# A change to a kernel

A Trainium2 kernel in raw Bass. Each change is traced through the code before it is run; then its result is given, and at the end why.

## The inputs

From the reference program:

~~~python
D_MODEL = 1024
BATCH = 1
SEQ = 1024
DEPTH = 1
DEC_BATCH = 8
DEC_SEQ = 1
PAST_LEN = 8192
PAGE_SIZE = 128
MIX_WIDTH = D_MODEL
LRU_WIDTH = (3 * MIX_WIDTH) // 8
LRU_HEADS = 6
LRU_HEAD_DIM = LRU_WIDTH // LRU_HEADS
CONV_WIDTH = 4
LRU_C = 8.0
MLSTM_WIDTH = (3 * MIX_WIDTH) // 8
MLSTM_HEADS = 4
MLSTM_HEAD_DIM = MLSTM_WIDTH // MLSTM_HEADS
MLSTM_CHUNK = 128
POOL_WIDTH = MIX_WIDTH - LRU_WIDTH - MLSTM_WIDTH
POOL_WINDOWS = (2, 4, 8, 16)
POOL_GROUPS = 4
POOL_GROUP_DIM = POOL_WIDTH // POOL_GROUPS
POOL_BUF = 15
D_FF = 4 * D_MODEL
EPS = 1e-6
IN_COLS = 2 * LRU_WIDTH + 4 * MLSTM_WIDTH + 2 * MLSTM_HEADS + POOL_WIDTH
kernel_name = "hybrid_rglru_mlstm_pool_decode_step"
~~~

The reference program's inputs, by name, type and shape:

~~~text
x_prompt: float32 [1, 1024, 1024]
x_sample: float32 [8, 1, 1024]
state_lru_h: float32 [1, 8, 384]
state_lru_conv: float32 [1, 8, 3, 384]
state_mlstm_C: float32 [1, 8, 4, 96, 96]
state_mlstm_n: float32 [1, 8, 4, 96]
state_mlstm_m: float32 [1, 8, 4]
state_pool: float32 [1, 8, 15, 256]
c_prompt: float32 [1, 1024]
c_sample: float32 [8, 1024]
norm1_g: float32 [1, 1024]
norm2_g: float32 [1, 1024]
w_ada: float32 [1, 1024, 6144]
b_ada: float32 [1, 6144]
w_in: float32 [1, 1024, 2568]
conv_w: float32 [1, 4, 384]
conv_b: float32 [1, 384]
lru_wa: float32 [1, 6, 64, 64]
lru_ba: float32 [1, 6, 64]
lru_wx: float32 [1, 6, 64, 64]
lru_bx: float32 [1, 6, 64]
lru_lam: float32 [1, 384]
mlstm_bi: float32 [1, 4]
mlstm_bf: float32 [1, 4]
mlstm_norm_g: float32 [1, 4, 96]
pool_w: float32 [1, 4, 64, 64]
pool_scale: float32 [1, 4, 64]
w_out: float32 [1, 1024, 1024]
w_ff1: float32 [1, 1024, 4096]
w_ff2: float32 [1, 4096, 1024]
final_g: float32 [1024]
~~~

## The kernel

This version passes the check below. Parts that the changes do not touch are left out, as marked.

~~~python
from contextlib import ExitStack
import numpy as np
import concourse.bass as bass
from concourse import mybir
ALU = mybir.AluOpType
ACT = mybir.ActivationFunctionType
AX_X = mybir.AxisListType.X
F32 = mybir.dt.float32
F32R = mybir.dt.float32r
P = 128
D = 1024
SEQ = 1024
DEC = 8
TOK = SEQ + DEC
CH = TOK // 3
NCH = 3
LAST = CH - DEC
KT = D // P
LRU_T = 3
ML_T = 3
POOL_T = 2
HEADS, HD = 4, 96
HV = HD + 1
CONV = 4
WINS = (2, 4, 8, 16)
HALVES = ((0, 64), (64, 128))
PBUF = 15
EPS = 1e-6
LC = 128
NLC = SEQ // LC
ROWS = HEADS * (NLC + 1)
VCOLS = HEADS * HD + 2 * HEADS
FF_BLOCKS = 4
NADA = 6 * KT
AH = KT // 2
NPAIR = NADA // 2
ADA_START = (0, 4, 1, 5, 2, 6, 3, 7)
ADA_FIRST = 2 * len(ADA_START)
N_MIX = 2 * LRU_T + 3 * ML_T + POOL_T
N_KQO = LRU_T + 3 * ML_T
N_OUT = KT
N_FF = FF_BLOCKS * 2 * KT
N_UNITS = N_MIX + N_OUT + N_FF
RAW = 4
FUS = 4
NEG_BIG = -3.0e38
_COLS = {}
# ... lines 48 to 53 left out
NCOLS = _at
UNIT_KIND = [("k", 0), ("k", 1)] + [("xr", t) for t in range(3)] + [("k", 2)] + [("q", t) for t in range(3)] + \
            [("o", t) for t in range(3)] + [("u", t) for t in range(2)] + [("gr", t) for t in range(3)]
KQO = ("k", "q", "o")
def unit_of(kind, t):
    return UNIT_KIND.index((kind, t))
# ... lines 60 to 68 left out
    def refill(key):
        return ("R", raw_at[key] + RAW)
# ... lines 71 to 89 left out
    after = {6: [("G1",)], 7: [("G2",)], 9: [("G3",)], 10: [("LRUC", 0)], 11: [("G4",)],
             12: [("LRUG", 0)], 13: [("LRUA", 0)], 14: [("LRUM", 0)], 15: [("LRUC", 1)],
             17: [("LRUG", 1)], 18: [("LRUA", 1)], 19: [("LRUM", 1)], 20: [("LRUC", 2)],
             22: [("LRUG", 2)], 23: [("LRUA", 2)], 24: [("LRUM", 2)], 25: [("SMA",)],
             26: [("TS",), ("LD", 0)]}
    o = 3 * N_KQO - 3 * ML_T
    for i, at in enumerate((1, 3, 5, 8, 10, 13, 16, 19)):
# ... lines 97 to 99 left out
    for at, steps in ((0, [("SMK",)]), (2, [("SMB", 0)]), (3, [("SMB", 1)]), (7, [("SMB", 2)]), (8, [("SMB", 3)]),
                      (9, [("LDO", 0)]), (10, [("SMC",), ("Y", 0)]), (12, [("Y", 1), ("POOLV", 0)]),
                      (14, [("YS",)]), (15, [("Y", 2), ("POOLV", 1)]), (16, [("Y", 3)]), (17, [("POOL", 0), ("POOLD",)]), (18, [("POOL", 1), ("Y", 4)]),
                      (19, [("Y", 5)]), (21, [("Y", 6)]), (22, [("Y", 7)])):
# ... lines 104 to 115 left out
AUX = ["X0", "X1", "X2", "X3", "X4"]
# ... lines 117 to 119 left out
    def add(key, bank):
        use[key] = (bank, count[bank])
        count[bank] += 1
# ... lines 123 to 157 left out
    def __init__(self, sem):
        self.sem, self.base, self.off = sem, 0, 0
    @property
    def at(self):
        return self.base + self.off
    def enter(self, i, per):
        self.before, self.per = self.at, per
        self.base, self.off = self.before + i * per, 0
    def leave(self, times):
        assert self.off == self.per, (self.off, self.per)
        self.base, self.off = self.before + times * self.per, 0
def norm_target(c, kt):
    return ("HS", 0, SEQ, DEC) if kt == KT else ("H", kt, c * CH, LAST if c == NCH - 1 else CH)
# ... lines 171 to 184 left out
def build(nc, I, O):
# ... lines 186 to 190 left out
    P_MIX = len(pieces)
    P_NORM = NCH * KT + 1
    P_FF = P_MIX + P_NORM
# ... lines 194 to 196 left out
    ADA_ORDER = [k[1] for k in raw_seq if k[0] == "ADA" and k[2] == 0]
    SHIFTED = KT - 2
    PER = NCH * RAW
    N_SQ = NCH * KT
    U_FF = N_MIX + N_OUT
    U_LAST = U_FF + (FF_BLOCKS - 1) * 2 * KT
    U_MID, P_MID = U_FF + 2 * KT, P_FF + NCH * KT
    P_LAST = P_FF + (FF_BLOCKS - 1) * NCH * KT
    N_LD_S = 1 + 4 + 2 * (4 + 1) + 1
    with ExitStack() as ctx:
        SLOT = TOK * 4
        top = [nc.sbuf_base + (-nc.sbuf_base) % 32]
        def region(size):
            a = top[0]
            top[0] += size + (-size) % 32
            return a
        def at(name, shape, off, dt=F32):
            return nc.alloc_sbuf_tensor_at(name, shape, dt, offset=off)
        def new(name, shape, dt=F32):
            return at(name, shape, region(int(np.prod(shape[1:])) * 4), dt)
        rH = top[0]
        H_hi = new("H_hi", [P, KT, TOK], F32R)
        H_lo = new("H_lo", [P, KT, TOK], F32R)
        rY = region(2 * KT * SLOT)
        Y_hi = at("Y_hi", [P, KT, TOK], rY, F32R)
        Y_lo = at("Y_lo", [P, KT, TOK], rY + KT * SLOT, F32R)
        RAWW = new("RAWW", [P, RAW, KT * P])
        W_hi = new("W_hi", [P, 2, KT * P], F32R)
        W_lo = new("W_lo", [P, 2, KT * P], F32R)
        rX = region(KT * SLOT)
        X = at("X", [P, KT, TOK], rX)
# ... lines 228 to 230 left out
        XR = [at(f"XR{t}", [P, SEQ + CONV - 1], slot[3 + t]) for t in range(3)]
        XC, RG = at("XC", [P, TOK], slot[6]), at("RG", [P, TOK], slot[7])
        IG, AG, TH = at("IG", [P, TOK], slot[11]), at("AG", [P, TOK], slot[12]), at("TH", [P, TOK], slot[13])
        BT, MU = at("BT", [P, TOK], slot[14]), at("MU", [P, TOK], slot[15])
        HS = [at(f"HS{t}", [P, TOK], slot[8 + t]) for t in range(3)]
        PA = [at(f"PA{j}", [P, TOK], slot[1 + j]) for j in range(2)]
        PB = [at(f"PB{j}", [P, TOK], slot[6 + j]) for j in range(2)]
        OUTN = at("OUTN", [P, KT, TOK], rY)
        WV_raw = at("WV_raw", [P, KT, VCOLS], rX)
        WV_lo = at("WV_lo", [P, KT, VCOLS], rX + KT * VCOLS * 4, F32R)
        VS = [at(f"VS{b}", [P, HEADS, HV], rX + 2 * KT * VCOLS * 4 + 1568 * b) for b in range(2)]
        inx_at = [rX]
        def inx(name, shape):
            a, size = inx_at[0], int(np.prod(shape[1:])) * 4
            inx_at[0] += size + (-size) % 32
            assert inx_at[0] <= rX + KT * SLOT, name
            return at(name, shape, a)
        K96 = [inx(f"K96_{b}", [HD, HEADS, LC]) for b in range(2)]
        Q96 = [inx(f"Q96_{b}", [HD, HEADS, LC]) for b in range(2)]
        VB = [inx(f"VB{b}", [P, HEADS, HV]) for b in range(2)]
        NM, EX = inx("NM", [P, HEADS, LC]), inx("EX", [P, HEADS, LC])
        KW, CN = inx("KW", [P, HEADS, HD]), inx("CN", [HD, HEADS, HV])
        T1, NUM = inx("T1", [P, HEADS, HV]), inx("NUM", [P, HEADS, HV])
        HM = [inx(f"HM{b}", [P, HEADS, HD]) for b in range(4)]
        OT = inx("OT", [P, ML_T, LC])
        FU = new("FU", [P, FUS, 3 * LC])
        ST = [new(f"ST{b}", [P, TOK]) for b in range(2)]
        rN = region(14 * LC * 4)
        SQ, SS = at("SQ", [P, 2, CH], rN), at("SS", [P, TOK], rN + 2 * CH * 4)
        GT = at("GT", [P, 2, CH], rN)
        CW = KT * (DEC + 1)
        MOD, CTX = new("MOD", [P, NADA, DEC + 1]), new("CTX", [P, CW + 32 - DEC - 1])
        CTS = at("CTS", [P, CW], rH)
        ADS = new("ADS", [P, 2 * P])
        COLS, IDN, ONE = new("COLS", [P, NCOLS]), new("IDN", [P, P]), new("ONE", [P, P])
        EPT, LS = new("EPT", [P, 1]), new("LS", [P, 6, LRU_T])
        XS, OUTC = new("XS", [P, LRU_T, DEC, CONV]), new("OUTC", [P, LRU_T, CONV - 1])
        OUTL = new("OUTL", [P, LRU_T, DEC + 1])
        SG = inx("SG", [P, 3 * ML_T, DEC])
        BDL = at("BDL", [P, 2 * LRU_T, P], slot[0])
        BDP = new("BDP", [P, POOL_T, P])
        UB, UO, UM = new("UB", [P, POOL_T, DEC, PBUF + 1]), new("UO", [P, POOL_T, PBUF]), new("UM", [P, DEC])
        MASK, T8 = inx("MASK", [P, LC]), new("T8", [P, DEC])
        GTE = inx("GTE", [P, 2 * HEADS, NLC + 1])
# ... lines 275 to 277 left out
        GR = at("GR", [ROWS, 14, LC], rN)
        R_I, R_F, R_T, R_U, R_LN, R_C, R_LF, R_BC, R_A, R_INT, R_M, R_NM, R_W, R_EM = range(14)
        GB, M0, SR = new("GB", [ROWS, 2]), new("M0", [ROWS, DEC]), new("SR", [ROWS, DEC, 4])
        MPC, BM, MP = new("MPC", [ROWS, 1]), new("BM", [1, 2 * ROWS]), new("MP", [1, ROWS])
        COL, DECB = inx("COL", [P, 4, ROWS]), inx("DECB", [HD, ROWS])
        SM4 = new("SM4", [P, 8, HEADS])
        VH = HD // 4
        CS, TC = at("CS", [P, VH, HD], slot[11]), at("TC", [P, VH // 4, HD], slot[11] + VH * HD * 4)
# ... lines 286 to 291 left out
        DB = [ctx.enter_context(nc.psum_tensor(f"D{c}", [P, 512], F32)) for c in range(NCH)]
        XB = {n: ctx.enter_context(nc.psum_tensor(n, [P, 512], F32)) for n in AUX}
        def dram(name, shape):
            return nc.dram_tensor(name, shape, F32).ap()
# ... lines 296 to 299 left out
        def col(name, k=0, n=1, p0=0, p1=P):
            a = _COLS[name][0] + k
            return COLS[p0:p1, a:a + n]
        def heads(ap):
            return ap.rearrange("p (h d) -> p h d", h=HEADS)
        def colh(k, c):
            return COL[:, k, :].rearrange("p (h c) -> p h c", c=NLC + 1)[:, :, c]
        def wide(ap, n):
            return ap.unsqueeze(2).to_broadcast([ap.shape[0], ap.shape[1], n])
        def over(ap, n):
            return ap.unsqueeze(1).to_broadcast([ap.shape[0], n, ap.shape[1]])
        def tile(t, i, a, b):
            if isinstance(i, int):
                return t[:, i, a:b]
            return t[:, bass.ds(i, 1), a:b].rearrange("p a n -> p (a n)")
        def sem(name):
            return ctx.enter_context(nc.semaphore(name))
        d_full = [sem(f"dense{c}_full") for c in range(NCH)]
        d_free = [sem(f"dense{c}_free") for c in range(NCH)]
        x_full = {b: sem(f"{b}_full") for b in AUX}
        x_free = {b: sem(f"{b}_free") for b in AUX}
        raw_in = [sem(f"raw{r}_in") for r in range(RAW)]
        w_hi_ready, w_lo_ready = sem("w_hi_ready"), sem("w_lo_ready")
        full_ready = sem("full_ready")
        hi_ready, lo_ready = sem("hi_ready"), sem("lo_ready")
        sq_ready, ss_done = sem("sq_ready"), sem("ss_done")
# ... lines 326 to 333 left out
        ld_xres = [sem(f"ld_xres{m}") for m in range(KT)]
# ... lines 335 to 354 left out
        fin_ready, out_done = sem("fin_ready"), sem("out_done")
        c_out, s_out = sem("c_out"), sem("s_out")
        def st_count(u, b):
            return sum(v % 2 == b and kind in KQO for v, (kind, _) in enumerate(UNIT_KIND[:u]))
        def raw_wait(e, key):
            n = raw_at[key]
            e.wait_ge(raw_in[n % RAW], 16 * (n // RAW + 1))
            return n % RAW
        def raw_slot(u):
            return raw_at[("W", u)] % RAW
        def load_raw(e, n):
            key = raw_seq[n]
            src = I["WADA"][2 * key[1] + key[2]] if key[0] == "ADA" else I["W"][key[1]]
            e.dma_start(RAWW[:, n % RAW, :], src).then_inc(raw_in[n % RAW], 16)
        def raw_used(e, n):
            key = raw_seq[n]
            if key[0] == "W":
                e.wait_ge(w_lo_ready, key[1] + 1)
            elif key[2]:
                wait_full(e, ("ADA", key[1]))
            else:
                e.wait_ge(ada_half, ADA_ORDER.index(key[1]) + 1)
        def mod_ready(e):
            b, n = use[("ADT", NPAIR - 1)]
            e.wait_ge(x_free[b], n + 1)
        def bank(key):
            return XB[use[key][0]]
        def wait_full(e, key):
            b, n = use[key]
            e.wait_ge(x_full[b], n + 1)
        def free(key):
            return x_free[use[key][0]]
        block = ctx.enter_context(nc.Block())
        @block.sync
        def _(sp):
            x_v = I["x"].rearrange("(k p) t -> p k t", p=P)
            def load_x(c):
                sp.dma_start(X0T[:, :, c * CH:(c + 1) * CH], x_v[:, :, c * CH:(c + 1) * CH]).then_inc(ld_x[c], 16)
            def load_o(c):
                sp.dma_start(OT[:], o_d.rearrange("(j p) t -> p j t", p=P)[:, :, c * LC:(c + 1) * LC]).then_inc(ld_o, 16)
# ... lines 395 to 409 left out
            for s in plan:
# ... lines 411 to 462 left out
                elif k == "SMA":
# ... lines 464 to 467 left out
                    sp.dma_start(sr_d.rearrange("b h k -> h b k"), SR[NLC::NLC + 1, :, :]).then_inc(sr_stored, 16)
                    sp.dma_start(O["m_s"], SR[:]).then_inc(out_done, 16)
                    sp.wait_ge(sr_stored, 16)
                    rows = sr_d.rearrange("b h k -> (b h) k")
# ... lines 472 to 501 left out
            def load_residual(m):
                sp.dma_start(X[:, m, :], I["x"][m * P:(m + 1) * P, :]).then_inc(ld_xres[m], 16)
            wait_full(sp, ("A", NLC - 1))
            wait_full(sp, ("U", NLC - 1))
# ... lines 506 to 512 left out
            for m in range(4, KT):
                load_residual(m)
            sp.dma_start(O["m_p"], MP[:]).then_inc(out_done, 16)
            sp.wait_ge(h_ready, LRU_T)
            sp.dma_start(O["lru"], OUTL[:]).then_inc(out_done, 16)
            sp.dma_start(O["conv_p"], OUTC[:]).then_inc(out_done, 16)
            sp.dma_start(O["conv_s"], XS[:]).then_inc(out_done, 16)
            sp.wait_ge(u_small, POOL_T)
            sp.dma_start(O["pool_p"], UO[:]).then_inc(out_done, 16)
            sp.dma_start(O["pool_s"], UB[:]).then_inc(out_done, 16)
            with sp.Fori(0, (N_OUT + N_FF - RAW) // RAW) as g:
                for j in range(RAW):
                    r = (N_MIX + NADA + j) % RAW
                    sp.wait_ge(w_lo_ready, g * RAW + (N_MIX + j + 1))
                    sp.dma_start(RAWW[:, r, :], I["W"][bass.ds(g * RAW + (N_MIX + RAW + j), 1)].rearrange("a p n -> p (a n)")
                                 ).then_inc(raw_in[r], 16)
            sp.wait_ge(w_lo_ready, N_UNITS - RAW + 1)
            sp.dma_start(RAWW[:, (N_UNITS + NADA) % RAW, :], I["W"][N_UNITS - 1]).then_inc(raw_in[(N_UNITS + NADA) % RAW], 16)
            y_v = O["y"].rearrange("(k p) t -> p k t", p=P)
            for c in range(NCH):
                for kt in range(KT):
                    sp.wait_ge(fin_ready, c * KT + kt + 1)
                    sp.dma_start(y_v[:, kt, c * CH:(c + 1) * CH], OUTN[:, kt, c * CH:(c + 1) * CH]).then_inc(out_done, 16)
            sp.wait_ge(s_out, 32)
            sp.wait_ge(out_done, 16 * (7 + NCH * KT))
        def piece_views(where, f):
            kind, kt, t0, n = where
            hi, lo = (Y_hi, Y_lo) if kind in ("Y", "Y3") else (H_hi, H_lo)
            if kind in ("Y3", "HS"):
                w = ML_T if kind == "Y3" else KT
                return hi[:, kt:kt + w, t0:t0 + n], lo[:, kt:kt + w, t0:t0 + n], \
                    FU[:, f, 0:w * n].rearrange("p (j t) -> p j t", j=w)
            return hi[:, kt, t0:t0 + n], lo[:, kt, t0:t0 + n], FU[:, f, 0:n]
        def views(key):
            return piece_views(target[key], full_at[key] % FUS)
        def norm_pieces(c):
            return range(KT + 1 if c == NCH - 1 else KT)
        def norm2_piece(c, kt):
            n = P_MIX + c * KT + kt
            return n, *piece_views(norm_target(c, kt), n % FUS)
        def norm_done(c):
            return (c + 1) * KT + (c == NCH - 1)
        def u_unit(j):
            return N_MIX - LRU_T - POOL_T + j
        def pool_windows(e, j, link):
            U, A, B = ST[u_unit(j) % 2], PA[j], PB[j]
            def doubled(dst, src, by, p0):
                link(e.tensor_tensor(dst[p0:P, by:SEQ], src[p0:P, by:SEQ], src[p0:P, 0:SEQ - by], ALU.add))
                link(e.tensor_copy(dst[p0:P, 0:by], src[p0:P, 0:by]))
# ... lines 562 to 569 left out
            for (p0, p1), src in zip(HALVES, (A, B)):
                link(e.tensor_tensor(src[p0:p1, 0:PBUF], src[p0:p1, 0:PBUF], col("fix", j * PBUF, PBUF, p0, p1), ALU.mult))
        def steps_of(paired=None):
            out = []
            for p in range(2):
                if p == paired:
                    out += [(2 * p + k % 2, k // 2, k % 3, 2 * p + k // 3) for k in range(6)]
                else:
                    out += [(j, c, c, j) for j in (2 * p, 2 * p + 1) for c in range(NCH)]
            return out
        def next_parts(paired):
            out = {}
            for p in range(2):
                if p or paired != 0:
                    out[6 * p] = (2 * p + 1, NCH - 1, 2 * p - 1)
                out[6 * p + 5 if p == paired else 6 * p + 3] = (2 * p + 2, 1 if p == paired else NCH - 1, 2 * p + (p == paired))
            return out
        WOVEN = ([], [], [], range(0, 3), range(3, 6), range(6, KT))
        FF_SLOT = [(P_FF + q) % FUS for q in range(PER)]
        @block.gpsimd
        def _(pool):
            def w_lo(u, raw, s):
                pool.wait_ge(w_hi_ready, u + 1)
                nc.gpsimd.tensor_tensor(W_lo[:, s, :], RAWW[:, raw, :], W_hi[:, s, :].bitcast(F32),
                                        ALU.subtract).then_inc(w_lo_ready, 1)
            def lo(n, hi_v, lo_v, fu_v):
                pool.wait_ge(hi_ready, n + 1)
                nc.gpsimd.tensor_tensor(lo_v, fu_v, hi_v.bitcast(F32), ALU.subtract).then_inc(lo_ready, 1)
            steps = Rise(pool_step)
            def link(ins):
                steps.off += 1
                ins.then_inc(pool_step, 1)
                pool.wait_ge(pool_step, steps.at)
            def add_square(n, c, s):
                pool.wait_ge(sq_ready, n + (N_SQ + 1))
                nc.gpsimd.tensor_tensor(SS[:, c * CH:(c + 1) * CH], SS[:, c * CH:(c + 1) * CH], SQ[:, s, :],
                                        ALU.add).then_inc(ss_done, 1)
                pool.wait_ge(ss_done, n + 1)
            nc.gpsimd.memset(SS[:], 0.0).then_inc(ss_zero, 1)
            for s in plan:
# ... lines 610 to 617 left out
                elif k in ("Y", "YS"):
                    if k == "Y" and s[1] == 0:
                        pool.wait_ge(s_out, 32)
                    lo(full_at[s], *views(s))
                elif k == "POOL":
                    for c in range(NCH):
                        lo(full_at[(*s, c)], *views((*s, c)))
                elif s == ("POOLV", 0):
                    pool.wait_ge(h_ready, LRU_T)
                    for c in range(NCH):
                        pool.wait_ge(d_free[c], u_unit(0) + 1)
                    pool_windows(nc.gpsimd, 0, link)
                    pool.wait_ge(u_kept, 1)
                    U = ST[u_unit(0) % 2]
                    for e, ((p0, p1), src) in enumerate(zip(HALVES, (PA[0], PB[0]))):
                        link(nc.gpsimd.tensor_scalar(src[p0:p1, 0:SEQ], src[p0:p1, 0:SEQ], col("inv_win", 0, 1, p0, p1), None, ALU.mult))
                        nc.gpsimd.tensor_tensor(U[p0:p1, 0:SEQ], src[p0:p1, 0:SEQ], U[p0:p1, 0:SEQ], ALU.subtract).then_inc(u_diff, 1)
                        pool.wait_ge(u_diff, e + 1)
            def clear():
                nc.gpsimd.memset(SS[:], 0.0).then_inc(ss_zero, 1)
            def units(first, g, hidden=None, piece=None, square=None, paired=None, between=None):
                parts = next_parts(paired)
                for q, (j, c, _, _) in enumerate(steps_of(paired)):
                    if q in parts:
                        v = parts[q][0]
                        w_lo(g * RAW + (first + v), (first + v + NADA) % RAW, (first + v) % 2)
                    if hidden is not None:
                        f = hidden * RAW + j
                        lo(piece + q, tile(Y_hi, f, c * CH, (c + 1) * CH),
                           tile(Y_lo, f, c * CH, (c + 1) * CH), FU[:, FF_SLOT[q], 0:CH])
                    if square is not None:
                        add_square(square + q, c, q % 2)
                    if between is not None and q >= 6:
                        between(q - 6)
            clear()
            pool.wait_ge(ss_zero, 2)
            units(N_MIX, 0, square=0)
            def lows(c, kts):
                for kt in kts:
                    lo(*norm2_piece(c, kt))
            units(N_MIX, 1, square=PER, paired=1, between=lambda k: lows(0, WOVEN[k]))
            w_lo(U_FF + 1, (U_FF + 1 + NADA) % RAW, (U_FF + 1) % 2)
            for c in range(1, NCH):
                lows(c, norm_pieces(c))
            clear()
            pool.wait_ge(ss_zero, 3)
            for g in range(KT // RAW):
                units(U_FF, g, hidden=g, piece=g * PER + P_FF, paired=0 if g == 0 else None)
# ... lines 666 to 677 left out
        def _(act):
            step = Rise(act_step)
            def link(ins):
                step.off += 1
                ins.then_inc(act_step, 1)
                act.wait_ge(act_step, step.at)
            def w_hi(u, raw, s, landed, bank=NCH - 1, uses=None):
                act.wait_ge(raw_in[raw], landed)
                if not (isinstance(u, int) and u < 2):
                    act.wait_ge(d_full[bank], u - 1 if uses is None else uses)
                nc.scalar.activation(W_hi[:, s, :], RAWW[:, raw, :], ACT.Copy).then_inc(w_hi_ready, 1)
            def hi(n, hi_v, fu_v):
                act.wait_ge(full_ready, n + 1)
                nc.scalar.activation(hi_v, fu_v, ACT.Copy).then_inc(hi_ready, 1)
            def hi_key(key):
                h, _, f = views(key)
                hi(full_at[key], h, f)
            def hi_norm(n, hi_v, lo_v, fu_v, shift, kt):
                if kt >= SHIFTED:
                    hi(n, hi_v, fu_v)
                else:
                    act.wait_ge(full_ready, n + 1)
                    nc.scalar.activation(hi_v, fu_v, ACT.Identity, bias=MOD[:, shift + kt, 0:1])
                    nc.scalar.activation(fu_v, fu_v, ACT.Identity, bias=MOD[:, shift + kt, 0:1]).then_inc(hi_ready, 1)
            def root(norm, c):
                wait_full(act, norm)
                nc.scalar.activation(SS[:, c * CH:(c + 1) * CH], bank(norm)[:, 0:CH], ACT.Sqrt, bias=EPT[:], scale=1.0 / D
                                     ).then_inc(free(norm), 1)
            act.wait_ge(ld_c, 16)
            nc.scalar.activation(CTS[:], CTX[:, 0:CW], ACT.Sigmoid).then_inc(sig_c, 1)
# ... lines 708 to 713 left out
            for s in plan:
# ... lines 715 to 742 left out
                elif k == "D":
# ... lines 744 to 766 left out
                    else:
                        q = NCH * t + c
                        back = [("D", N_MIX - LRU_T + (q - 2) // NCH, (q - 2) % NCH)] if q >= 2 else [("N", NCH - 1, KT)]
                        act.wait_ge(full_ready, full_at[back[0]] + 1)
                        nc.scalar.activation(GT[:, q % 2, :], src, ACT.Gelu_apprx_tanh).then_inc(d_free[c], 1)
                        hi_key(s)
                elif k == "LRUG":
# ... lines 774 to 823 left out
            def units(first, g, hidden=None, piece=None, square=None, paired=None, between=None):
                parts = next_parts(paired)
                for q, (j, c, bank, v) in enumerate(steps_of(paired)):
                    if q in parts:
                        w, last, use_of = parts[q]
                        w_hi(g * RAW + (first + w), (first + w + NADA) % RAW, (first + w) % 2,
                             g * 16 + 16 * ((first + w + NADA) // RAW + 1), last, g * RAW + (first + use_of + 1))
                    n = g * RAW + (first + v + 1)
                    if hidden is not None:
                        act.wait_ge(d_full[bank], n)
                        act.wait_ge(full_ready, piece + (q - 1))
                        nc.scalar.activation(GT[:, q % 2, :], DB[bank][:, 0:CH], ACT.Relu).then_inc(d_free[bank], 1)
                        hi(piece + q, tile(Y_hi, hidden * RAW + j, c * CH, (c + 1) * CH), FU[:, FF_SLOT[q], 0:CH])
                    if square is not None:
                        act.wait_ge(d_free[bank], n)
                        if square + q >= 2:
                            act.wait_ge(ss_done, square + (q - 1))
                        nc.scalar.activation(SQ[:, q % 2, :], tile(X, g * RAW + j, c * CH, (c + 1) * CH), ACT.Square).then_inc(sq_ready, 1)
                    if between is not None and q >= 6:
                        between(q - 6)
            units(N_MIX, 0, square=0)
            mod_ready(act)
            def roots(n, k):
                for c in {2: (0,), 4: (1,), 5: (2,)}.get(k, ()):
                    root(("NORM", n, c), c)
            def highs(c, kts):
                for kt in kts:
                    hi_norm(*norm2_piece(c, kt), 3 * KT, kt)
            def after_out(k):
                if k < 5:
                    roots(2, k)
                highs(0, WOVEN[k])
            units(N_MIX, 1, square=PER, paired=1, between=after_out)
            u = U_FF + 1
            w_hi(u, (u + NADA) % RAW, u % 2, 16 * ((u + NADA) // RAW + 1))
            root(("NORM", 2, 2), 2)
            for c in range(1, NCH):
                highs(c, norm_pieces(c))
            for g in range(KT // RAW):
                units(U_FF, g, hidden=g, piece=g * PER + P_FF, paired=0 if g == 0 else None)
            with act.Fori(0, KT // RAW) as g:
# ... lines 865 to 875 left out
        def _(dve):
            step = Rise(dve_step)
            V = nc.vector
            def link(ins):
                step.off += 1
                ins.then_inc(dve_step, 1)
                dve.wait_ge(dve_step, step.at)
            def tell(ins, s, n):
                ins.then_inc(s, 1)
                dve.wait_ge(s, n)
            def slot_free(n):
                if not (isinstance(n, int) and n < FUS):
                    dve.wait_ge(lo_ready, n - (FUS - 1))
                return (n % FUS) if isinstance(n, int) else None
            def put_free(ins, key):
                tell(ins, free(key), use[key][1] + 1)
# ... lines 892 to 898 left out
            def modulation(key):
                j, (bk, n) = 2 * key[1], use[key]
                wait_full(dve, key)
                ps = XB[bk][:, 0:32].rearrange("p (e b) -> p e b", e=2)[:, :, 0:DEC + 1]
                put_free(V.tensor_tensor(MOD[:, j:j + 2, :], ps, wide(col("b_ada", j, 2), DEC + 1), ALU.add), key)
                if j // KT in (1, 4):
                    link(V.scalar_tensor_tensor(out=MOD[:, j:j + 2, :], in0=MOD[:, j:j + 2, :], scalar=1.0,
                                                in1=wide(col("g1" if j < 2 * KT else "g2", j % KT, 2), DEC + 1), op0=ALU.add, op1=ALU.mult))
            def normed(x, c, kt, n, shift, scale):
                f = slot_free(n)
                if kt < KT:
                    _, _, a, w = norm_target(c, kt)
                    one = V.scalar_tensor_tensor(out=FU[:, f, 0:w], in0=x[:, kt, a:a + w], scalar=MOD[:, scale + kt, 0:1],
                                                 in1=SS[:, a:a + w], op0=ALU.mult, op1=ALU.mult)
                    if kt >= SHIFTED:
                        link(one)
                        one = V.tensor_scalar(FU[:, f, 0:w], FU[:, f, 0:w], MOD[:, shift + kt, 0:1], None, ALU.add)
                    one.then_inc(full_ready, 1)
                else:
                    v = FU[:, f, 0:KT * DEC].rearrange("p (k b) -> p k b", k=KT)
                    link(V.tensor_tensor(v, x[:, :, SEQ:], over(SS[:, SEQ:], KT), ALU.mult))
                    link(V.tensor_tensor(v, v, MOD[:, scale:scale + KT, 1:], ALU.mult))
                    V.tensor_tensor(v, v, MOD[:, shift:shift + KT, 1:], ALU.add).then_inc(full_ready, 1)
            def inverse_root(norm, c):
                b, n = use[norm]
                dve.wait_ge(x_free[b], n + 1)
                link(V.reciprocal(SS[:, c * CH:(c + 1) * CH], SS[:, c * CH:(c + 1) * CH]))
# ... lines 926 to 937 left out
            for s in plan:
# ... lines 939 to 1057 left out
                    put_free(V.tensor_tensor(KW[:], heads(bank(("KT", c))[:, 0:HEADS * HD]), wide(colh(1, c), HD), ALU.mult), ("KT", c))
# ... lines 1059 to 1061 left out
                elif k == "AB":
                    c = s[1]
                    A, B = ("A", c), ("B", c)
# ... lines 1065 to 1101 left out
                elif k == "POOLV":
# ... lines 1103 to 1106 left out
                    U = ST[u % 2]
# ... lines 1108 to 1119 left out
                elif k == "POOLD":
                    U = ST[u_unit(1) % 2]
# ... lines 1122 to 1138 left out
                elif k == "SMB":
# ... lines 1140 to 1147 left out
                    VQ = VH // 4
# ... lines 1149 to 1166 left out
                    dve.wait_ge(smc_root, 1)
                    link(V.reciprocal(D32[:, 6:7], D32[:, 5:6]))
                    tell(V.tensor_scalar(H32[:], H32[:], D32[:, 6:7], None, ALU.mult), smc_y, 1)
            def units(first, g, residual=None, hidden=None, piece=None, paired=None, between=None):
                for q, (j, c, bank, v) in enumerate(steps_of(paired)):
                    a, n = c * CH, g * RAW + (first + v + 1)
                    if hidden is not None:
                        dve.wait_ge(d_free[bank], n)
                        slot_free(piece + q)
                        V.tensor_tensor(FU[:, FF_SLOT[q], 0:CH], GT[:, q % 2, :], GT[:, q % 2, :], ALU.mult).then_inc(full_ready, 1)
                        continue
                    gate, tiles = residual
                    m_x, m_g = tiles * RAW + j, tiles * RAW + (gate + j)
                    dve.wait_ge(d_full[bank], n)
                    w = CH
                    if c == NCH - 1:
                        w = LAST
                        link(V.tensor_tensor(T8[:], DB[bank][:, LAST:CH], tile(MOD, m_g, 1, DEC + 1), ALU.mult))
                        link(V.tensor_tensor(tile(X, m_x, SEQ, TOK), tile(X, m_x, SEQ, TOK), T8[:], ALU.add))
                    tell(V.scalar_tensor_tensor(out=tile(X, m_x, a, a + w), in0=DB[bank][:, 0:w], scalar=tile(MOD, m_g, 0, 1),
                                                in1=tile(X, m_x, a, a + w), op0=ALU.mult, op1=ALU.add), d_free[bank], n)
                    if between is not None and q >= 6:
                        between(q - 6)
            mod_ready(dve)
            def pieces2(c, kts):
                for kt in kts:
                    normed(X, c, kt, P_MIX + c * KT + kt, 3 * KT, 4 * KT)
            def after_out(k):
                if k == 2:
                    inverse_root(("NORM", 2, 0), 0)
                pieces2(0, WOVEN[k])
            for g in range(N_OUT // RAW):
                for m in range(g * RAW, (g + 1) * RAW):
                    dve.wait_ge(ld_xres[m], 16)
                units(N_MIX, g, residual=(2 * KT, g), paired=1 if g else None, between=after_out if g else None)
            for c in range(1, NCH):
                inverse_root(("NORM", 2, c), c)
                pieces2(c, norm_pieces(c))
# ... lines 1205 to 1221 left out
            units(U_LAST + KT, 0, residual=(5 * KT, 0))
            def final(c, kts):
                for kt in kts:
                    a, b = c * CH, (c + 1) * CH
                    V.scalar_tensor_tensor(out=OUTN[:, kt, a:b], in0=X[:, kt, a:b], scalar=col("gf", kt), in1=SS[:, a:b],
                                           op0=ALU.mult, op1=ALU.mult).then_inc(fin_ready, 1)
            def after_last(k):
                if k == 2:
                    inverse_root(("NORM", 3, 0), 0)
                final(0, WOVEN[k])
# ... lines 1232 to 1236 left out
        def _(pe):
            T = nc.tensor
            def take(key):
                b, n = use[key]
                if n:
                    pe.wait_ge(x_free[b], n)
                return XB[b]
            def done(ins, key):
                ins.then_inc(x_full[use[key][0]], 1)
            def ada(i, half):
                raw = raw_wait(pe, ("ADA", i, half))
                ps = take(("ADA", i)) if half == 0 else bank(("ADA", i))
                for j in range(AH):
                    k = (AH * half + j) * (DEC + 1)
                    one = T.matmul(ps[32 * j:32 * j + 32, 0:2 * P], CTX[:, k:k + 32], RAWW[:, raw, j * 2 * P:(j + 1) * 2 * P],
                                   start=(half == 0), stop=(half == 1), tile_position=(0, 32 * j))
                if half:
                    done(one, ("ADA", i))
                else:
                    one.then_inc(ada_half, 1)
            def ada_turn(key):
                bk, n = use[("ADA", key[1])]
                pe.wait_ge(x_free[bk], n + 1)
                ps = take(key)
                for e in range(2):
                    one = T.matmul(ps[:, 16 * e:16 * e + DEC + 1], ADS[:, e * P:(e + 1) * P], col("sel", 0, DEC + 1), start=True, stop=True)
                done(one, key)
            def sum_squares(key, c, added, upto):
                pe.wait_ge(added, upto)
                ps = take(key)
                done(T.matmul(ps[:, 0:CH], ONE[:], SS[:, c * CH:(c + 1) * CH], start=True, stop=True), key)
            def dense(s, c, hi, lo, bank):
                for kt in range(KT):
                    w_h, w_l = W_hi[:, s, kt * P:(kt + 1) * P], W_lo[:, s, kt * P:(kt + 1) * P]
                    a, b = c * CH, (c + 1) * CH
                    T.matmul(DB[bank][:, 0:CH], w_h, hi[:, kt, a:b], start=(kt == 0), stop=False)
                    T.matmul(DB[bank][:, 0:CH], w_h, lo[:, kt, a:b], start=False, stop=False)
                    one = T.matmul(DB[bank][:, 0:CH], w_l, hi[:, kt, a:b], start=False, stop=(kt == KT - 1))
                one.then_inc(d_full[bank], 1)
# ... lines 1276 to 1400 left out
                    for c in range(NCH):
                        key = (*s, c)
                        done(T.matmul(take(key)[:, 0:CH], BDP[:, j, :], ST[u % 2][:, c * CH:(c + 1) * CH], start=True, stop=True), key)
            def units(first, g, hi, lo, ready, paired=False, norm=None):
                for k in range(2 * NCH):
                    j, c, bank, v = (k % 2, k // 2, k % 3, k // 3) if paired else (k // 3, k % 3, k % 3, k // 3)
                    if k == 0 or k == (1 if paired else NCH):
                        pe.wait_ge(w_lo_ready, g * 2 + (first + j + 1))
                    pe.wait_ge(lo_ready, ready(c))
                    pe.wait_ge(d_free[bank], g * 2 + (first + v))
                    dense((first + j) % 2, c, hi, lo, bank)
                    if norm is not None and k in (2, 4, 5):
                        n, base = norm
                        done_c = (2, 4, 5).index(k)
                        sum_squares(("NORM", n, done_c), done_c, ss_done, base + NCH * (KT - 2) + 2 * (done_c + 1))
            def ff1(b, u, pairs):
                with pe.Fori(*pairs) as g:
                    units(u, b * KT + g, H_hi, H_lo, lambda c: P_MIX + norm_done(c))
            def ff2(b, u, p, pairs):
                with pe.Fori(*pairs) as g:
                    units(u, b * KT + g, Y_hi, Y_lo, lambda c: b * (2 * PER) + (p + NCH * (KT - 1) + c + 1))
            with pe.Fori(0, N_OUT // 2 - 1) as g:
                units(N_MIX, g, Y_hi, Y_lo, lambda c: P_MIX)
            units(N_MIX, N_OUT // 2 - 1, Y_hi, Y_lo, lambda c: P_MIX, paired=True, norm=(2, 0))
            units(U_FF, 0, H_hi, H_lo, lambda c: P_MIX + norm_done(c), paired=True)
            ff1(0, U_FF, (1, KT // 2))
            ff2(0, U_FF + KT, P_FF, (0, KT // 2))
            with pe.Fori(0, FF_BLOCKS - 2) as b:
                ff1(b, U_MID, (0, KT // 2))
                ff2(b, U_MID + KT, P_MID, (0, KT // 2))
            ff1(0, U_LAST, (0, KT // 2))
            ff2(0, U_LAST + KT, P_LAST, (0, KT // 2 - 1))
            units(U_LAST + KT, KT // 2 - 1, Y_hi, Y_lo, lambda c: P_LAST + NCH * (KT - 1) + c + 1, paired=True, norm=(3, N_SQ))
def kernel(**inputs):
    import concourse.bacc as bacc
    from concourse.bass_utils import run_bass_kernel_spmd
    a = {k: np.ascontiguousarray(v) for k, v in inputs.items()}
    f32 = np.float32
    def units(w):
        k, n = w.shape
        return w.reshape(k // P, P, n // P, P).transpose(2, 1, 0, 3).reshape(n // P, P, (k // P) * P)
    def tiles(v):
        return v.reshape(-1, P).T
    w_in = a["w_in"][0]
# ... lines 1445 to 1452 left out
    W = np.concatenate([np.stack([cut_units[kind][t] for kind, t in UNIT_KIND]), units(a["w_out"][0])] + mlp)
# ... lines 1454 to 1461 left out
    sel = np.tile(np.eye(32, DEC + 1, dtype=f32), (P // 32, 1))
# ... lines 1463 to 1497 left out
    I = {n[3:]: nc.dram_tensor(n, v.shape, mybir.dt.from_np(v.dtype), kind="ExternalInput").ap() for n, v in arrays.items()}
    O = {n: nc.dram_tensor(f"out_{n}", s, F32, kind="ExternalOutput").ap() for n, s in outs.items()}
# ... lines 1500 to 1515 left out
~~~

## The check

Each version is built for the chip and then run in the instruction-level simulator with its race detector on. The run must end, and the outputs must be finite and agree with the reference within bounds. A version can fail by a data race, a semaphore race, a deadlock, NaN or inf, wrong values, a read of memory that it has not written, or a refusal by the build. The simulator fills memory that was never written with NaN and refuses most reads of bytes that still belong to an earlier tile. The race detector takes semaphore waits and drains, with what follows from them, as order. Queue order serves between TensorE's matmuls and transposes, except in the row-tile case below; on another engine it does not order a compute instruction's write after an earlier compute instruction's read, whatever the distance. It also counts as data races, when nothing orders them, two engines on one PSUM bank and 32-partition quadrant, reads included; two matmuls from different row tiles of one tiling mode into one bank and quadrant; and two Pool instructions in which different Q7 cores both read or both write the same 16 partitions, the cores being counted from each operand's start partition. A wait on an engine's compute instruction covers its earlier compute instructions. Most reads of SBUF or PSUM bytes last written under another tensor's name are refused, padding included.

## Change 1, to the kernel above

~~~diff
--- before.py
+++ after.py
@@ -40,7 +40,8 @@
 N_KQO = LRU_T + 3 * ML_T
 N_OUT = KT
 N_FF = FF_BLOCKS * 2 * KT
-N_UNITS = N_MIX + N_OUT + N_FF
+OUT_USES = 2 * KT
+N_UNITS = N_MIX + OUT_USES + N_FF
 RAW = 4
 FUS = 4
 NEG_BIG = -3.0e38
@@ -198,7 +199,10 @@
     SHIFTED = KT - 2
     PER = NCH * RAW
     N_SQ = NCH * KT
-    U_FF = N_MIX + N_OUT
+    U_FF = N_MIX + OUT_USES
+    SKEW = OUT_USES - N_OUT
+    OUT_STEPS = [(m, 0, m) for m in range(KT)] + [(KT + m, c, m) for m in range(KT) for c in (1, 2)]
+    OUT_LAST = {v: k for k, (v, _, _) in enumerate(OUT_STEPS)}
     U_LAST = U_FF + (FF_BLOCKS - 1) * 2 * KT
     U_MID, P_MID = U_FF + 2 * KT, P_FF + NCH * KT
     P_LAST = P_FF + (FF_BLOCKS - 1) * NCH * KT
@@ -520,14 +524,18 @@
             sp.wait_ge(u_small, POOL_T)
             sp.dma_start(O["pool_p"], UO[:]).then_inc(out_done, 16)
             sp.dma_start(O["pool_s"], UB[:]).then_inc(out_done, 16)
-            with sp.Fori(0, (N_OUT + N_FF - RAW) // RAW) as g:
+            for u in range(N_MIX + RAW, U_FF + RAW):
+                r = (u + NADA) % RAW
+                sp.wait_ge(w_lo_ready, u - RAW + 1)
+                sp.dma_start(RAWW[:, r, :], I["W"][N_MIX + (u - N_MIX) % KT if u < U_FF else u - SKEW]).then_inc(raw_in[r], 16)
+            with sp.Fori(0, N_FF // RAW - 1) as g:
                 for j in range(RAW):
-                    r = (N_MIX + NADA + j) % RAW
-                    sp.wait_ge(w_lo_ready, g * RAW + (N_MIX + j + 1))
-                    sp.dma_start(RAWW[:, r, :], I["W"][bass.ds(g * RAW + (N_MIX + RAW + j), 1)].rearrange("a p n -> p (a n)")
+                    r = (U_FF + NADA + j) % RAW
+                    sp.wait_ge(w_lo_ready, g * RAW + (U_FF + j + 1))
+                    sp.dma_start(RAWW[:, r, :], I["W"][bass.ds(g * RAW + (U_FF - SKEW + RAW + j), 1)].rearrange("a p n -> p (a n)")
                                  ).then_inc(raw_in[r], 16)
             sp.wait_ge(w_lo_ready, N_UNITS - RAW + 1)
-            sp.dma_start(RAWW[:, (N_UNITS + NADA) % RAW, :], I["W"][N_UNITS - 1]).then_inc(raw_in[(N_UNITS + NADA) % RAW], 16)
+            sp.dma_start(RAWW[:, (N_UNITS + NADA) % RAW, :], I["W"][N_UNITS - SKEW - 1]).then_inc(raw_in[(N_UNITS + NADA) % RAW], 16)
             y_v = O["y"].rearrange("(k p) t -> p k t", p=P)
             for c in range(NCH):
                 for kt in range(KT):
@@ -585,6 +593,7 @@
                 out[6 * p + 5 if p == paired else 6 * p + 3] = (2 * p + 2, 1 if p == paired else NCH - 1, 2 * p + (p == paired))
             return out
         WOVEN = ([], [], [], range(0, 3), range(3, 6), range(6, KT))
+        OUT_NORM = {KT + 3 + i: range(i, i + 1) for i in range(KT)}
         FF_SLOT = [(P_FF + q) % FUS for q in range(PER)]
         @block.gpsimd
         def _(pool):
@@ -651,11 +660,18 @@
                         between(q - 6)
             clear()
             pool.wait_ge(ss_zero, 2)
-            units(N_MIX, 0, square=0)
             def lows(c, kts):
                 for kt in kts:
                     lo(*norm2_piece(c, kt))
-            units(N_MIX, 1, square=PER, paired=1, between=lambda k: lows(0, WOVEN[k]))
+            for k, (v, c, m) in enumerate(OUT_STEPS):
+                u = N_MIX + v + 1
+                if k == KT:
+                    pool.wait_ge(w_lo_ready, u)
+                if k >= KT and c == 1:
+                    w_lo(u, (u + NADA) % RAW, u % 2)
+                add_square(k, c, k % 2)
+                if k in OUT_NORM:
+                    lows(0, OUT_NORM[k])
             w_lo(U_FF + 1, (U_FF + 1 + NADA) % RAW, (U_FF + 1) % 2)
             for c in range(1, NCH):
                 lows(c, norm_pieces(c))
@@ -827,8 +843,8 @@
                     if q in parts:
                         w, last, use_of = parts[q]
                         w_hi(g * RAW + (first + w), (first + w + NADA) % RAW, (first + w) % 2,
-                             g * 16 + 16 * ((first + w + NADA) // RAW + 1), last, g * RAW + (first + use_of + 1))
-                    n = g * RAW + (first + v + 1)
+                             g * 16 + 16 * ((first + w + NADA) // RAW + 1), last, g * RAW + (first - SKEW + use_of + 1))
+                    n = g * RAW + (first - SKEW + v + 1)
                     if hidden is not None:
                         act.wait_ge(d_full[bank], n)
                         act.wait_ge(full_ready, piece + (q - 1))
@@ -841,24 +857,36 @@
                         nc.scalar.activation(SQ[:, q % 2, :], tile(X, g * RAW + j, c * CH, (c + 1) * CH), ACT.Square).then_inc(sq_ready, 1)
                     if between is not None and q >= 6:
                         between(q - 6)
-            units(N_MIX, 0, square=0)
-            mod_ready(act)
+            def out_done(v):
+                k = OUT_LAST[v]
+                return k % NCH, N_MIX + k // NCH + 1
+            def highs(c, kts):
+                for kt in kts:
+                    hi_norm(*norm2_piece(c, kt), 3 * KT, kt)
+            def weights(u):
+                v = u - N_MIX - 2
+                w_hi(u, (u + NADA) % RAW, u % 2, 16 * ((u + NADA) // RAW + 1),
+                     *(out_done(v) if v >= 0 else (NCH - 1, u - 1)))
+            for k, (v, c, m) in enumerate(OUT_STEPS):
+                if c <= 1:
+                    weights(N_MIX + v + 1)
+                act.wait_ge(d_free[k % NCH], N_MIX + k // NCH + 1)
+                if k >= 2:
+                    act.wait_ge(ss_done, k - 1)
+                nc.scalar.activation(SQ[:, k % 2, :], X[:, m, c * CH:(c + 1) * CH], ACT.Square).then_inc(sq_ready, 1)
+                if k == KT:
+                    mod_ready(act)
+                    root(("NORM", 2, 0), 0)
+                if k in OUT_NORM:
+                    highs(0, OUT_NORM[k])
+            root(("NORM", 2, 1), 1)
+            weights(U_FF + 1)
+            highs(1, norm_pieces(1))
+            root(("NORM", 2, 2), 2)
+            highs(2, norm_pieces(2))
             def roots(n, k):
                 for c in {2: (0,), 4: (1,), 5: (2,)}.get(k, ()):
                     root(("NORM", n, c), c)
-            def highs(c, kts):
-                for kt in kts:
-                    hi_norm(*norm2_piece(c, kt), 3 * KT, kt)
-            def after_out(k):
-                if k < 5:
-                    roots(2, k)
-                highs(0, WOVEN[k])
-            units(N_MIX, 1, square=PER, paired=1, between=after_out)
-            u = U_FF + 1
-            w_hi(u, (u + NADA) % RAW, u % 2, 16 * ((u + NADA) // RAW + 1))
-            root(("NORM", 2, 2), 2)
-            for c in range(1, NCH):
-                highs(c, norm_pieces(c))
             for g in range(KT // RAW):
                 units(U_FF, g, hidden=g, piece=g * PER + P_FF, paired=0 if g == 0 else None)
             with act.Fori(0, KT // RAW) as g:
@@ -1167,38 +1195,44 @@
                     dve.wait_ge(smc_root, 1)
                     link(V.reciprocal(D32[:, 6:7], D32[:, 5:6]))
                     tell(V.tensor_scalar(H32[:], H32[:], D32[:, 6:7], None, ALU.mult), smc_y, 1)
+            def add_residual(c, bank, n, m_x, m_g):
+                a, w = c * CH, CH
+                dve.wait_ge(d_full[bank], n)
+                if c == NCH - 1:
+                    w = LAST
+                    link(V.tensor_tensor(T8[:], DB[bank][:, LAST:CH], tile(MOD, m_g, 1, DEC + 1), ALU.mult))
+                    link(V.tensor_tensor(tile(X, m_x, SEQ, TOK), tile(X, m_x, SEQ, TOK), T8[:], ALU.add))
+                tell(V.scalar_tensor_tensor(out=tile(X, m_x, a, a + w), in0=DB[bank][:, 0:w], scalar=tile(MOD, m_g, 0, 1),
+                                            in1=tile(X, m_x, a, a + w), op0=ALU.mult, op1=ALU.add), d_free[bank], n)
             def units(first, g, residual=None, hidden=None, piece=None, paired=None, between=None):
                 for q, (j, c, bank, v) in enumerate(steps_of(paired)):
-                    a, n = c * CH, g * RAW + (first + v + 1)
+                    a, n = c * CH, g * RAW + (first - SKEW + v + 1)
                     if hidden is not None:
                         dve.wait_ge(d_free[bank], n)
                         slot_free(piece + q)
                         V.tensor_tensor(FU[:, FF_SLOT[q], 0:CH], GT[:, q % 2, :], GT[:, q % 2, :], ALU.mult).then_inc(full_ready, 1)
                         continue
                     gate, tiles = residual
-                    m_x, m_g = tiles * RAW + j, tiles * RAW + (gate + j)
-                    dve.wait_ge(d_full[bank], n)
-                    w = CH
-                    if c == NCH - 1:
-                        w = LAST
-                        link(V.tensor_tensor(T8[:], DB[bank][:, LAST:CH], tile(MOD, m_g, 1, DEC + 1), ALU.mult))
-                        link(V.tensor_tensor(tile(X, m_x, SEQ, TOK), tile(X, m_x, SEQ, TOK), T8[:], ALU.add))
-                    tell(V.scalar_tensor_tensor(out=tile(X, m_x, a, a + w), in0=DB[bank][:, 0:w], scalar=tile(MOD, m_g, 0, 1),
-                                                in1=tile(X, m_x, a, a + w), op0=ALU.mult, op1=ALU.add), d_free[bank], n)
+                    add_residual(c, bank, n, tiles * RAW + j, tiles * RAW + (gate + j))
                     if between is not None and q >= 6:
                         between(q - 6)
             mod_ready(dve)
             def pieces2(c, kts):
                 for kt in kts:
                     normed(X, c, kt, P_MIX + c * KT + kt, 3 * KT, 4 * KT)
-            def after_out(k):
-                if k == 2:
+            for k, (v, c, m) in enumerate(OUT_STEPS):
+                if k < KT:
+                    u = N_MIX + v + 1
+                    dve.wait_ge(w_lo_ready, u)
+                    dve.wait_ge(w_hi_ready, u + 1)
+                    V.tensor_tensor(W_lo[:, u % 2, :], RAWW[:, (u + NADA) % RAW, :], W_hi[:, u % 2, :].bitcast(F32),
+                                    ALU.subtract).then_inc(w_lo_ready, 1)
+                    dve.wait_ge(ld_xres[m], 16)
+                add_residual(c, k % NCH, N_MIX + k // NCH + 1, m, 2 * KT + m)
+                if k == KT + 1:
                     inverse_root(("NORM", 2, 0), 0)
-                pieces2(0, WOVEN[k])
-            for g in range(N_OUT // RAW):
-                for m in range(g * RAW, (g + 1) * RAW):
-                    dve.wait_ge(ld_xres[m], 16)
-                units(N_MIX, g, residual=(2 * KT, g), paired=1 if g else None, between=after_out if g else None)
+                if k in OUT_NORM:
+                    pieces2(0, OUT_NORM[k])
             for c in range(1, NCH):
                 inverse_root(("NORM", 2, c), c)
                 pieces2(c, norm_pieces(c))
@@ -1401,17 +1435,20 @@
                     for c in range(NCH):
                         key = (*s, c)
                         done(T.matmul(take(key)[:, 0:CH], BDP[:, j, :], ST[u % 2][:, c * CH:(c + 1) * CH], start=True, stop=True), key)
-            def units(first, g, hi, lo, ready, paired=False, norm=None):
+            def units(first, g, hi, lo, ready, paired=False, norm=None, norm_late=None):
                 for k in range(2 * NCH):
                     j, c, bank, v = (k % 2, k // 2, k % 3, k // 3) if paired else (k // 3, k % 3, k % 3, k // 3)
                     if k == 0 or k == (1 if paired else NCH):
                         pe.wait_ge(w_lo_ready, g * 2 + (first + j + 1))
                     pe.wait_ge(lo_ready, ready(c))
-                    pe.wait_ge(d_free[bank], g * 2 + (first + v))
+                    pe.wait_ge(d_free[bank], g * 2 + (first - SKEW + v))
                     dense((first + j) % 2, c, hi, lo, bank)
-                    if norm is not None and k in (2, 4, 5):
-                        n, base = norm
-                        done_c = (2, 4, 5).index(k)
+                    if norm_late is not None and k == 0:
+                        key, late_c, upto = norm_late
+                        sum_squares(key, late_c, ss_done, upto)
+                    if norm is not None and k in norm[2]:
+                        n, base, at = norm
+                        done_c = at.index(k)
                         sum_squares(("NORM", n, done_c), done_c, ss_done, base + NCH * (KT - 2) + 2 * (done_c + 1))
             def ff1(b, u, pairs):
                 with pe.Fori(*pairs) as g:
@@ -1419,10 +1456,17 @@
             def ff2(b, u, p, pairs):
                 with pe.Fori(*pairs) as g:
                     units(u, b * KT + g, Y_hi, Y_lo, lambda c: b * (2 * PER) + (p + NCH * (KT - 1) + c + 1))
-            with pe.Fori(0, N_OUT // 2 - 1) as g:
-                units(N_MIX, g, Y_hi, Y_lo, lambda c: P_MIX)
-            units(N_MIX, N_OUT // 2 - 1, Y_hi, Y_lo, lambda c: P_MIX, paired=True, norm=(2, 0))
-            units(U_FF, 0, H_hi, H_lo, lambda c: P_MIX + norm_done(c), paired=True)
+            for k, (v, c, m) in enumerate(OUT_STEPS):
+                u = N_MIX + v
+                if c <= 1:
+                    pe.wait_ge(w_lo_ready, u + 1)
+                pe.wait_ge(lo_ready, P_MIX)
+                pe.wait_ge(d_free[k % NCH], N_MIX + k // NCH)
+                dense(u % 2, c, Y_hi, Y_lo, k % NCH)
+                if k == KT + 1:
+                    sum_squares(("NORM", 2, 0), 0, ss_done, KT)
+            sum_squares(("NORM", 2, 1), 1, ss_done, NCH * KT - 1)
+            units(U_FF, 0, H_hi, H_lo, lambda c: P_MIX + norm_done(c), paired=True, norm_late=(("NORM", 2, 2), 2, NCH * KT))
             ff1(0, U_FF, (1, KT // 2))
             ff2(0, U_FF + KT, P_FF, (0, KT // 2))
             with pe.Fori(0, FF_BLOCKS - 2) as b:
@@ -1430,7 +1474,7 @@
                 ff2(b, U_MID + KT, P_MID, (0, KT // 2))
             ff1(0, U_LAST, (0, KT // 2))
             ff2(0, U_LAST + KT, P_LAST, (0, KT // 2 - 1))
-            units(U_LAST + KT, KT // 2 - 1, Y_hi, Y_lo, lambda c: P_LAST + NCH * (KT - 1) + c + 1, paired=True, norm=(3, N_SQ))
+            units(U_LAST + KT, KT // 2 - 1, Y_hi, Y_lo, lambda c: P_LAST + NCH * (KT - 1) + c + 1, paired=True, norm=(3, N_SQ, (2, 4, 5)))
 def kernel(**inputs):
     import concourse.bacc as bacc
     from concourse.bass_utils import run_bass_kernel_spmd
~~~

### Trace

1. Hunks, in order.
 - Constants: `OUT_USES` = 16, so `N_UNITS` = 17+16+64 = 97. `U_FF` = 33, `SKEW` = 8. `OUT_STEPS` has 24 entries: k = 0..7 is (m,0,m), and k = 8..23 is (8+i,c,i) with c = 1,2.
 - SP: an unrolled refill for u = 21..36, a shorter `Fori`, and a shifted last load; touches RAWW, `raw_in`, `w_lo_ready`.
 - `OUT_NORM`: keys 11..18 map to pieces 0..7.
 - Pool: a step loop with `w_lo` for units 26..33, `add_square` and `lows`.
 - ACT: `SKEW` in `units`; a loop of weights, squares, roots and highs; a local `out_done`.
 - DVE: `add_residual` factored out; W_lo for units 18..25 written by DVE.
 - PE: `SKEW`, `norm_late`, a 3-tuple `norm`, and a step loop using D0..D2 in rotation k%3.

2. Weight indices. Is each unit given the right weights? For u < 33, `N_MIX + (u - N_MIX) % KT`: u = 21→W[21], 24→W[24], 25→W[17], 32→W[24]. From u = 33, `u - SKEW` gives W[25], the first FF unit, and u = 36 gives W[28]. The `Fori` has 64/4-1 = 15 trips: g = 0, j = 0 loads unit 37 from W[29]; g = 14, j = 3 loads unit 96 from W[88]. W has 17+8+64 = 89 rows, so W[88] is its last. The closing load is the spare unit 97 into slot 145%4 = 1, reading W[97-8-1] = W[88]. All in bounds.

3. RAWW reuse. Unit u overwrites unit u-4's slot after `w_lo_ready` ≥ u-3, that is, after unit u-4 was subtracted. For u = 37 the `Fori` waits 34, which is unit 33; for 97 the wait is 94, unit 93. Unit subtraction follows `w_hi_ready` ≥ u+1, so ACT's read of the slot is covered too. `raw_in` holds one DMA in flight per slot, and ACT waits 16*((u+48)//4+1), the full count. U_FF moved by 8, so slot and parity classes are the same (25%4 = 33%4 = 1).

4. `w_lo_ready` now has two incrementing engines. Can a wait be met by the wrong one? Pool finishes unit 17 in the plan (value 18). DVE at k = 0 waits 18, writes unit 18; at k = 7 it waits 25 and makes 26. Pool at k = 8 waits `u` = 26, then writes units 26..33 at k = 8,10,..,22, then 34. DVE never returns to this semaphore's increments. The sequence is one chain, so each value has a single author.

5. W_hi/W_lo overwrite. Unit u must wait for unit u-2's matmuls. u = 18 uses the fallback (bank 2, 17): unit 16's last chunk. u = 19 uses `out_done(0)`: bank 0, 18, step 0. u = 26 → v = 7: k = 7, bank 1, 17+2+1 = 20. u = 28 → v = 9: OUT_LAST = 11, bank 2, 21. u = 33 → v = 14: k = 21, bank 0, 25. u = 34 → v = 15: k = 23, bank 2, 25. Each is the last step of unit u-2, and the DVE or Pool subtraction is behind `w_hi_ready`. PE's read of unit u-2 also followed its W_lo, so W_hi's reader is done. The DVE subtraction takes SBUF f32 inputs from partition 0 and writes F32R to SBUF; TensorE reads what was written under W_lo.

6. Does the local `def out_done(v)` in ACT shadow a semaphore used earlier in that function? The SP wait is `16 * (7 + NCH * KT)`; SP increments it for m_s, m_p, lru, conv_p, conv_s, pool_p, pool_s and 24 y pieces. That is all 31, so ACT has no use of the semaphore to shadow.

7. PSUM banks. PE step k waits `d_free[k % NCH]` ≥ 17+k//3. Step 0 needs 17, left by the mix units; step 3 needs 18, DVE's step 0; step 23 needs 24, step 20. DVE reads after `d_full` 17+k//3+1 and increments `d_free` to the same number. After step 23 every bank stands at 25 = U_FF-SKEW, exactly what FF's first `d_free` wait asks. Unit 33's last dense in the paired group is k = 4, bank 1, value 27: ACT's part (2,1,1) waits 33-8+1+1 = 27. DVE and ACT `n` carry the same skew. U_MID and U_LAST derive from U_FF. The lines left out of the three FF loops are not judged.

8. X and squares. The group wait on `ld_xres` became one per step: DVE waits `ld_xres[m]` at k = m < 8, before its first write of tile m, and all eight are past before c = 1. ACT squares X after `d_free`, which `tell` raises after the linked decode columns. SQ[k%2] is reused after `ss_done` ≥ k-1, so add k-2 is finished. Pool waits `sq_ready` ≥ k+25. SQ shares bytes with GT; the first write follows `d_free[0]` ≥ 18, behind PE's `lo_ready` ≥ P_MIX, hence all gelu products are consumed.

9. Norm sums. c = 0 is complete after k = 7, and PE waits `ss_done` 8. The last c = 1 add is k = 22, value 23 = `NCH*KT - 1`. c = 2 is 24. Roots touch only their own chunk of SS, and Pool is then adding to others. PE order (0,1,2) and ACT root order are the old ones, so `use` counts on the aux banks keep their order. `norm_late` supplies key, 2, 24; the last norm call supplies all three tuple members.

10. Deadlock around k = 8..9? ACT at k = 8 stays in `root` until PE has run step 9 and its sum. Step 9 uses unit 25 (ACT's k = 7, DVE's k = 7), bank 0 freed by step 6, and Pool's add 7. None needs ACT past k = 8. DVE at k = 9 then waits for that root. PE step 10 needs unit 26: ACT issued its hi before the root, Pool its lo at k = 8. Closed.

11. Middle trips with norm pieces: k = 11. DVE adds step 11 and writes piece 0; ACT squares 11, then converts; Pool adds 11, then subtracts. At k = 15 DVE waits `lo_ready` ≥ P_MIX+1, Pool's work at k = 11. ACT at k = 12 asks for step 11, which PE reaches unaided. H may be written now: dense mix readers finished before step 0, and the out steps read Y.

12. Tail. After k = 23 PE sums c = 1; ACT roots it, issues `weights(34)`, then `highs(1)`. Pool does W_lo 34 before `lows(1)`, so ACT's order matches. DVE's inverse root of c = 2 waits ACT's root 2, which waits PE's `norm_late` after FF dense k = 0. That dense needs unit 33, `lo_ready` P_MIX+8 (pieces at k = 11..18) and `d_free` 25, none behind c = 1 or 2. Pool then clears SS only after all lows, which follow every SS read. First FF lo units are 35,36,37, after 34. No cycle.

13. Weighing. No fault was met. The riskiest new access is DVE's write of W_lo beside Pool's; it is closed by `dve.wait_ge(w_lo_ready, u)`, `dve.wait_ge(w_hi_ready, u + 1)` and Pool's wait at `k == KT`. Remaining doubt lies in left-out lines that may use `N_UNITS` or the old counts. The forecast is a pass.

Verdict before the run: it passes the check (chance of passing: 87 in 100).

### Result

The version passed the check.

## Why change 1 passed

A near version failed with a semaphore race:

~~~text
SemaphoreRace: PE (I-7577) waits for semaphore $121 w_lo_ready >= 18, which can be met by Pool (I-688) (incremented it to 18) and also by DVE (I-4142) (incremented it to 19): on hardware the wait may pass after either.
~~~

From that version to this one:

~~~diff
--- before.py
+++ after.py
@@ -1224,4 +1224,5 @@
                 if k < KT:
                     u = N_MIX + v + 1
+                    dve.wait_ge(w_lo_ready, u)
                     dve.wait_ge(w_hi_ready, u + 1)
                     V.tensor_tensor(W_lo[:, u % 2, :], RAWW[:, (u + NADA) % RAW, :], W_hi[:, u % 2, :].bitcast(F32),
~~~

The place most likely to break was the hand-over of `w_lo_ready` from Pool to DVE. PE's first output step (u = 17) waits `w_lo_ready` ≥ 18, meaning that Pool has written unit 17's W_lo.

DVE's first W_lo is unit 18. Without the added line it waits only for `w_hi_ready` ≥ 19. ACT's `weights(18)` asks for landed raw weights and `d_full[2]` ≥ 17, and neither depends on Pool's subtraction for unit 17. DVE's increment was therefore not ordered after Pool's.

The near version's message names exactly this: PE's wait for 18 can be met by Pool (to 18) and by DVE (to 19).

The only differing line, `dve.wait_ge(w_lo_ready, u)`, has u = 18 at k = 0, so DVE increments only after Pool's 18. At k = 7 it waits 25 and raises the value to 26. The return hand-over is Pool's `pool.wait_ge(w_lo_ready, u)` at `k == KT`, u = 26.

The rule comes from the message: a wait must not be meetable by an increment that it did not count and that is ordered neither after the wait nor after the increments it counted. On a chip the near version could let PE pass its wait for 18 before Pool had written unit 17's W_lo (not run).

The trace in hindsight. The forecast was right. Step 4 decided it, and step 13 named the right risk and the line that closes it. Recounted: 18 to 26 on DVE, units 26 to 34 on Pool, banks at 25, W[88] as the last row.

Step 4 took Pool's value 18 from the plan, whose lines are partly left out; the near message confirms that increment. Step 6 rests partly on left-out ACT lines, and steps 7 and 13 left the unprinted FF lines and uses of `N_UNITS` open. The pass settles those doubts for the simulator check only. Step 4 did not spell out that `w_hi_ready` alone leaves Pool unordered.

To carry over. When a change moves some increments of a counting semaphore to another engine, check at each hand-over that the new engine's first increment is ordered after the old engine's last one, or after every wait that counts on the old engine's increments; a wait on a third engine's semaphore serves only if that one follows the old engine's increment or those waits.
